# A change to a kernel

A Trainium2 kernel in raw Bass. Each change is traced through the code before it is run; then its result is given, and at the end why.

## The inputs

From the reference program:

~~~python
D_MODEL = 2048
BATCH = 1
SEQ = 256
DEPTH = 2
CHUNK = 64
N_LEFT_CHUNKS = 8
BAND = (N_LEFT_CHUNKS + 1) * CHUNK
A_HEADS = 16
A_HEAD_DIM = 64
A_WIDTH = A_HEADS * A_HEAD_DIM
MAX_REL = 128
N_REL = 2 * MAX_REL + 1
S5_WIDTH = D_MODEL // 2
S5_GROUP = 16
S5_GROUPS = S5_WIDTH // S5_GROUP
S5_STATE = 64
DT_MIN = 0.001
DT_MAX = 0.1
C_HEADS = 16
C_HEAD_DIM = 128
C_WIDTH = C_HEADS * C_HEAD_DIM
Q_BLOCK = 128
EVEN_MIX = A_WIDTH + S5_WIDTH
W_IN_EVEN = 3 * A_WIDTH + S5_WIDTH + A_WIDTH + S5_WIDTH
W_IN_ODD = 3 * C_WIDTH + C_WIDTH + C_HEADS
N_EVEN = (DEPTH + 1) // 2
N_ODD = DEPTH // 2
EPS = 1e-6
N_EVEN_2 = (DEPTH + 1) // 2
N_ODD_2 = DEPTH // 2
NORM_EPS = 1e-6
NEG_INF = -1e30
FORCE_SCORE = 1e30
TINY = 1e-30
D_A = D_MODEL
A_DK = 128
A_HEADS_2 = D_A // 128
A_DV = D_A // A_HEADS_2
A_QK = A_HEADS_2 * A_DK
A_CHUNK = 64
D_B = D_MODEL
B_HEADS = 16
B_DH = D_B // B_HEADS
B_KV = 4
B_HPG = B_HEADS // B_KV
B_KVW = B_KV * B_DH
CMP_LEN = 32
CMP_STRIDE = 16
SEL_LEN = 64
def setup_inputs(seed=0):
    out = dict(first_inputs(seed))
    for name, value in second_inputs(seed + 1).items():
        if name != "x":
            out[name + "_2"] = value
    return out
def setup_inputs(seed=0):
    import zlib
    import numpy as np
    out = dict(_drawn_inputs(seed))
    spreads = {}
    factors = {'norm_even_g': 3.808,
     's5_lambda_re': 64.0,
     's5_lambda_im': 33.88,
     's5_log_dt': 34.128,
     's5_b_re': 47.48,
     's5_b_im': 48.336,
     's5_c_re': 47.368,
     's5_c_im': 48.808,
     'w_glu': 3.265,
     'b_glu': 33.26,
     'norm_odd_g': 8.0}
    for name, (base, spread) in spreads.items():
        noise = np.random.default_rng([zlib.crc32(name.encode()), seed]).standard_normal(out[name].shape)
        drawn = base * np.exp(spread * noise) if base else spread * noise
        out[name] = __import__('jax').numpy.asarray(drawn.astype(out[name].dtype))
    for name, factor in factors.items():
        out[name] = (out[name] * factor).astype(out[name].dtype)
    return out
~~~

## The kernel

This version passes the check below. Parts that the changes do not touch are left out, as marked.

~~~python
from contextlib import ExitStack
import math
import numpy as np
import concourse.bass as bass
from concourse import mybir
F32 = mybir.dt.float32
U32 = mybir.dt.uint32
ALU = mybir.AluOpType
ACT = mybir.ActivationFunctionType
AX_X = mybir.AxisListType.X
P = 128
T = 256
D = 2048
KT = D // P
# ... lines 15 to 22 left out
HEADS = 16
# ... lines 24 to 52 left out
def columns(spec):
    out, at = {}, 0
    for name, width in spec:
        out[name] = (at, width)
        at += width
    return out, at
PARAMS, N_PARAMS = columns([
    ("g_even", KT), ("g_odd", KT), ("g_final", KT), ("g_even2", KT), ("g_odd2", KT), ("g_final2", KT),
    ("lam_re", 32), ("lam_im", 32), ("log_dt", 32), ("d_skip", PAIRS), ("b_glu", PAIRS),
    ("b_forget", 1), ("lb", HEADS), ("gain", HEADS), ("pe_k", CMP_LEN), ("pe_v", CMP_LEN),
    ("rg", RGB * 16)])
RG_COLS = dict(w=0, b=4, ba=5, bi=6, lam=7)
# ... lines 65 to 71 stand in the diff
        self.base, self.n, self.i, self.per = 0, 0, 0, 0
    def mark(self, instruction):
        instruction.then_inc(self.sem, 1)
        self.n += 1
        return instruction
    def settle(self):
        self.eng.wait_ge(self.sem, self.base + self.i * self.per + self.n)
# ... lines 79 to 83 left out
class Load:
    def __init__(self, slot, src, width, freed, others=0):
        self.slot, self.src, self.width, self.freed, self.others = slot, src, width, freed, others
class Phase:
    def __init__(self, turns, units, loads, scratch=()):
        self.turns, self.units, self.loads, self.scratch = turns, units, loads, scratch
class Fast:
    def __init__(self, ph, pairs, kh, first, one_set=False):
        self.ph, self.pairs, self.kh, self.first, self.one_set = ph, pairs, kh, first, one_set
# ... lines 93 to 96 left out
def plan(phases):
    units = 0
# ... lines 99 to 124 left out
def program(nc, a, out):
    with ExitStack() as ctx:
        def sb(name, shape, dt=F32):
            return ctx.enter_context(nc.sbuf_tensor(name, shape, dt))
        def signal(name):
            s = ctx.enter_context(nc.semaphore(name))
            signals.append(s)
            return s
        signals = []
        psum = ctx.enter_context(nc.psum_tensor("psum", [P, 8, 512], F32))
        bank = [psum[:, n, :] for n in range(8)]
# ... lines 136 to 141 left out
        def pcol(name, a0=0, width=None):
            c, w = PARAMS[name]
            return par[:, c + a0:c + a0 + (w - a0 if width is None else width)]
        def ccol(name, a0=0, width=None):
            c, w = CONSTS[name]
            return con[:, c + a0:c + a0 + (w - a0 if width is None else width)]
        ident, ones = ccol("ident"), ccol("ones")
        ssq = sb("ssq", [P, T])
        rstd = sb("rstd", [P, T])
# ... lines 151 to 167 left out
        wide_a = sb("wide_a", [P, 8, T])
# ... lines 169 to 183 left out
        def tiles(name, n):
            return lambda i: a[name][ds(i, 1), n].rearrange("a p n -> (a p) n")
        even1 = Phase(PAIRS, 6, [Load(n, tiles("w_even1", n), SLOT, n + 1) for n in range(4)] +
                      [Load(6, None, 0, 6, 2)] +
                      [Load(n, tiles("w_even1", n), SLOT, n + 1) for n in range(4, 6)])
        glu = Phase(1, 8, [Load(n, tiles("w_glu", n), SLOT, 2 * n + 2) for n in range(4)])
        def four(name, slots):
# ... lines 191 to 197 stand in the diff
        hgrn = Phase(HEADS, 14, [Load((0, 1, 2, 4)[n], tiles("w_hgrn", n), SLOT, (6, 7, 13, 14)[n]) for n in range(4)],
                     (3,))
        gates = Phase(1, 1, [Load(3, tiles("w_gates", 0), KT * 3 * HEADS + P - 3 * HEADS, 1)])
        cmp_in = Phase(GROUPS, 2, [Load((5, 6)[n], tiles("w_cmp_in", n), SLOT, n + 1) for n in range(2)])
        cmp_w1 = Phase(1, 4, [Load((4, 2, 3, 6)[n], tiles("w_cmp1", n), SLOT, n + 1) for n in range(4)] +
                       [Load(9, tiles("w_cmp2", 0), 2 * P, 4)])
        nsa = Phase(GROUPS, 42, [Load(n % 4, tiles("w_nsa", n), SLOT, 7 * (n // 2) + 6 + n % 2) for n in range(12)],
                    (5, 6))
        out3 = Phase(8, 14, four("w_out3", (0, 1, 2, 3)), (5, 6, 8, 9))
        rg = Phase(RGB, 14, [Load(n, tiles("w_rg", n), SLOT, (6, 7, 13, 14)[n]) for n in range(4)] +
                   [Load(7, tiles("w_rgg", 0), 8 * P, 11)])
        first, rest = four("w_out4", (0, 1, 2, 3)), [Load(8 + n, tiles("w_out4b", n), 8 * P, 7 * n + 7)
                                                     for n in range(2)]
        out4 = Phase(4, 14, [first[0], first[1], rest[0], first[2], first[3], rest[1]])
        phases = plan([even1, glu, out1, forget, odd1, out2, hgrn, cmp_in, gates, cmp_w1, nsa, out3,
# ... lines 213 to 216 left out
        fast_odd = Fast(odd1, tuple((2 * n, 2 * n + 1, None) for n in range(4)), 8, 8, True)
# ... lines 218 to 223 left out
        def at(slot, c0, c1):
            if slot < RING:
                return ring[:, slot, c0:c1]
            if slot == 7:
                return ring[:, 6, HALF_SLOT + c0:HALF_SLOT + c1]
            return mix_flat[:, (20, 24)[slot - 8] * T + c0:(20, 24)[slot - 8] * T + c1]
# ... lines 230 to 265 left out
        sums_odd = [sums_in(mix_flat[:, 0:4 * 8 * P], 8)[:, f] for f in range(4)]
# ... lines 267 to 276 left out
        q_two, k_two, v_two, z_two, gate_two = w2, w5, w8, w6[:, 0, :, :], w6[:, 1, :, :]
# ... lines 278 to 283 left out
        raw, raw_last = mix[:, 16:32, :], mix[:, 0:16, :]
# ... lines 285 to 287 left out
        used = ctx.enter_context(nc.semaphore("used"))
# ... lines 289 to 293 left out
        def done(ph, i, unit):
            return ph.base + i * ph.units + unit
        def wait_load(pe, ph, i, n):
            ld = ph.loads[n]
            pe.wait_ge(landed[ld.slot], ld.land0 + i * ld.land_per)
        def tile(ph, n, t):
            return at(ph.loads[n].slot, t * P, (t + 1) * P)
        squares = signal("squares")
        ssq_ready = signal("ssq_ready")
        sum_ready = signal("sum_ready")
        rms_guess = signal("rms_guess")
# ... lines 305 to 310 stand in the diff
        sq_ready = signal("sq_ready")
        x_final = signal("x_final")
        sums_made, forms_made = signal("sums_made"), signal("forms_made")
        first_read, later_read = signal("first_read"), signal("later_read")
        q_ready, k_ready, v_ready = signal("q_ready"), signal("k_ready"), signal("v_ready")
        s_ready = signal("s_ready")
# ... lines 317 to 334 left out
        f_in, f_ln, f_cum, ck_ready = (signal(n) for n in ("f_in", "f_ln", "f_cum", "ck_ready"))
        cum_made = signal("cum_made")
# ... lines 337 to 366 left out
        nc_ = sb("neg_cum", [16, T])
        fl = wide_a[0:16, 0:4, :]
# ... lines 369 to 386 left out
        def after(n):
            return n + CREDIT
# ... lines 389 to 396 left out
        def _(sp):
            def fill(ph, ld, i, first):
# ... lines 399 to 412 left out
                else:
                    back, unit = ld.free_later
                    sp.wait_ge(used, ph.base + (i + back) * ph.units + unit)
                sp.dma_start(at(ld.slot, 0, ld.width), ld.src(i)).then_inc(landed[ld.slot], 16)
# ... lines 417 to 440 left out
        def _(pe):
# ... lines 442 to 450 left out
            def values(ph, i, n, dst, units=1):
# ... lines 452 to 456 left out
                mm.then_inc(used, units)
            def norm(out_n):
                pe.wait_ge(ssq_ready, after(out_n + 1))
                pe.matmul(bank[7][:, 0:T], ones, ssq[:, :], start=True, stop=False)
                pe.wait_ge(tail_squared, after(2 * out_n + 2))
                pe.matmul(bank[7][:, 0:T], ones, sq[:, 1, :], start=False, stop=True).then_inc(sum_ready, 1)
            def norm_pair(out_n):
                pe.wait_ge(ssq_ready, after(out_n + 1))
# ... lines 465 to 477 stand in the diff
                        pe.wait_ge(squares, after(k // 4 + 1))
                    mm = pe.matmul(bank[7][:, 0:T], ones, mix[:, k, :], start=k == 0, stop=k == KT - 1)
                mm.then_inc(sum_ready, 1)
            def block_products(f, i, q, act, sums, sums_needed, late=None, banks_free=(), hooks=(), begun=0,
                               tokens_out=False, last_form=None):
# ... lines 483 to 486 left out
                def run(unit, dst, weight, tokens, new, k0=0, k1=kh):
                    for j in range(k0, k1):
                        stationary, moving = (tokens(j), weight(j)) if tokens_out else (weight(j), tokens(j))
                        mm = pe.matmul(dst, stationary, moving, start=new and j == 0,
# ... lines 491 to 504 left out
                pe.wait_ge(first_read, after(2 * g))
# ... lines 506 to 511 left out
                pe.wait_ge(later_read, after(5 * g - 1))
                run(2, second, form(0), lambda j: sums[1][:, j], True, 0, upto)
                pe.wait_ge(later_read, after(5 * g))
# ... lines 515 to 530 left out
                pe.wait_ge(later_read, after(5 * g + 1))
                run(4, second, block(2), lambda j: sums[2][:, j], False)
                pe.wait_ge(first_read, after(2 * g + 1))
# ... lines 534 to 537 left out
                pe.wait_ge(later_read, after(5 * g + 2))
                run(6, second, form(2), lambda j: act(1, j, later), False)
                pe.wait_ge(sums_made, after(sums_needed))
                pe.wait_ge(later_read, after(5 * g + 3))
# ... lines 542 to 643 left out
            unscaled(lambda k: tile(even1, 0, k), bank[0][:, 0:T], raw, 0)
# ... lines 645 to 649 left out
                if b > 3:
                    pe.wait_ge(glu_t, after(b - 3))
                if b % 2 == 0:
                    wait_load(pe, glu, 0, b // 2)
                glu_block(b, 7 if b < 3 else 0, 8)
            pe.wait_ge(o_used, after(PAIRS))
# ... lines 656 to 663 stand in the diff
                s_base = 2 * PAIRS
                def scores():
                    k_pair = fast_odd.number(i, 1)
                    pe.wait_ge(first_read, after(2 * k_pair + 2))
                    pe.wait_ge(later_read, after(5 * k_pair + 5))
                    for e in range(2):
                        causal_scores(bank[3 + e], k_two[:, e, :], q_two[:, e, :]).then_inc(s_ready, 1)
# ... lines 671 to 673 left out
                def mix_values():
                    v_pair = fast_odd.number(i, 2)
                    pe.wait_ge(o_used, after(PAIRS + i))
                    pe.wait_ge(first_read, after(2 * v_pair + 2))
                    pe.wait_ge(later_read, after(5 * v_pair + 5))
                    for e in range(2):
                        pe.wait_ge(pt_used, after(s_base + 2 * i + e + 1))
                        o = bank[7][:, e * T:(e + 1) * T]
                        pe.matmul(o, v_two[:, e, 0:P], probT[:, e, 0:T], start=True, stop=False)
# ... lines 683 to 694 stand in the diff
                block_products(fast_odd, i, 1, of_h, sums_odd, 12)
                block_products(fast_odd, i, 2, of_h, sums_odd, 12, None, (), ((3, scores),), 0, True)
                block_products(fast_odd, i, 3, of_h, sums_odd, 12, None, (),
                               ((3, lambda: turn(0)), (4, lambda: turn(1)), (6, mix_values)))
            two_heads(0, True)
            with pe.Fori(1, TWO_HEADS) as i:
# ... lines 701 to 732 left out
            def attend(j):
                v_pair = fast_h.number(j, 1)
                pe.wait_ge(att_ready, after(j + 1))
                pe.wait_ge(first_read, after(2 * v_pair + 2))
                pe.wait_ge(later_read, after(5 * v_pair + 5))
# ... lines 738 to 755 left out
            def head(i, first, second=False):
                f_pair = fast_h.number(i, 0)
                if first:
# ... lines 759 to 766 left out
                    pe.wait_ge(first_read, after(2 * f_pair + 2))
                    values(hgrn, 0, 2, bank[0])
                    pe.wait_ge(later_read, after(5 * f_pair + 5))
# ... lines 770 to 785 left out
            pe.wait_ge(first_read, after(2 * last_pair + 2))
# ... lines 787 to 789 left out
            pe.wait_ge(later_read, after(5 * last_pair + 5))
# ... lines 791 to 833 left out
            def all_read(i, q):
                g = fast_nsa.number(i, q)
                pe.wait_ge(first_read, after(2 * g + 2))
                pe.wait_ge(later_read, after(5 * g + 5))
# ... lines 838 to 885 left out
            def rg_block(i, first):
# ... lines 887 to 897 left out
                def plain(n, dst, units):
# ... lines 899 to 901 left out
                    mm.then_inc(used, units)
# ... lines 903 to 920 left out
        def _(s):
            st = Steps(s, step_sem["act"])
            def norm(n, loaded=True):
                if not loaded:
                    st.mark(s.activation(unused[:, :], ccol("ones", 0, 1), ACT.Abs_reciprocal_sqrt))
                st.settle()
                s.wait_ge(sum_ready, after(n + 1))
                s.activation(rstd[:, :], bank[7][:, 0:T], ACT.Abs_reciprocal_sqrt, bias=ccol("eps"), scale=1.0 / D)\
                    .then_inc(rms_guess, 1)
            def norm_pair():
# ... lines 931 to 933 left out
                s.activation(rstd[:, :], nv, ACT.Abs_reciprocal_sqrt).then_inc(rms_guess, 1)
                s.wait_ge(final_mean, after(1))
                s.activation(sq[:, 0, :], ssq[:, :], ACT.Abs_reciprocal_sqrt).then_inc(final_guess, 1)
            def keep_raw(block, g, dst):
                s.activation(dst, block, ACT.Copy, scale=g).then_inc(raw_ready, 1)
            def first_reads(f, i, q, dst, added=None, between=None):
                n_pair = f.number(i, q)
                s.wait_ge(used, done(f.ph, i, 7 * q + 1))
                s.wait_ge(later_read, after(5 * n_pair - 1))
                s.activation(kept, bank[f.bank(q)][:, 0:P], ACT.Copy).then_inc(first_read, 1)
                if between is not None:
                    between()
                s.wait_ge(used, done(f.ph, i, 7 * q + 5))
                if added is not None:
                    s.wait_ge(x_added, after(added))
                s.activation(dst[:, 0, 0:P], bank[f.bank(q)][:, 0:P], ACT.Copy).then_inc(first_read, 1)
            def block_reads(f, turns, first, x_before, tail=None, g=None, x_raw=None, scaled=None,
                            between=None):
# ... lines 952 to 960 left out
                def turn(n, final, between=None):
                    i = first + n
                    for q in range(2):
# ... lines 964 to 967 left out
                        if final and q:
                            for c in range(2):
# ... lines 970 to 978 left out
                                if scaled is not None:
                                    square = s.activation(sq_scaled[:, c, :], one(x, k), ACT.Square,
                                                          scale=scaled[:, k])
# ... lines 982 to 1003 left out
            s.activation(s5t[:, 0, :], pcol("log_dt"), ACT.Exp).then_inc(s5_act, 1)
            s.wait_ge(sp_in, after(1))
            st.mark(s.activation(rgt[:, 1, :], rgt[:, 0, :], ACT.Exp, scale=-1.0))
            s.activation(lbt[:, 1, :], lbt[:, 0, :], ACT.Exp).then_inc(sp_exp, 1)
            s.wait_ge(s5_mid, after(1))
            s.activation(s5[:, 0, 0:32], s5t[:, 1, :], ACT.Exp).then_inc(s5_act, 1)
# ... lines 1010 to 1019 left out
            with s.Fori(0, PAIRS) as i:
                s.wait_ge(used, done(even1, i, 1))
                s.wait_ge(first_scaled, after(1))
                s.wait_ge(y_used, after(i))
                s.activation(uT[:, :], bank[0][:, 0:T], ACT.Copy).then_inc(u_ready, 1)
                s.wait_ge(used, done(even1, i, 2))
                s.activation(qT[:, :], bank[1][:, 0:T], ACT.Copy, scale=64 ** -0.5).then_inc(q_ready, 1)
# ... lines 1027 to 1033 left out
                s.wait_ge(used, done(even1, i, 3))
                s.activation(kT[:, :], bank[0][:, 0:T], ACT.Copy).then_inc(k_ready, 1)
                s.wait_ge(used, done(even1, i, 4))
                s.activation(vN[:, :], bank[1][:, 0:T], ACT.Copy).then_inc(v_ready, 1)
# ... lines 1038 to 1041 left out
                s.wait_ge(used, done(even1, i, 5))
                s.activation(gate[:, :], bank[0][:, 0:T], ACT.Tanh, scale=0.5).then_inc(za_tanh, 1)
                for e in range(2):
                    s.wait_ge(pt_ready, after(2 * i + e + 1))
                    s.activation(probT[:, e, :], bank[HEAD_BANKS[e]][:, 0:384], ACT.Copy).then_inc(pt_used, 1)
                s.wait_ge(used, done(even1, i, 6))
                s.activation(sq[:, 0, :], bank[1][:, 0:T], ACT.Tanh, scale=0.5).then_inc(zb_tanh, 1)
                s.wait_ge(gelu_in, after(i + 1))
                s.activation(sq[:, 1, :], w4[:, 1, :], ACT.Tanh, scale=GELU_S).then_inc(gelu_t, 1)
            for b in range(8):
                s.wait_ge(used, done(glu, 0, b + 1))
                s.wait_ge(glu_mixed, after(b - 1))
                s.activation(sq[:, b % 2, :], bank[GLU_BANKS[b % 4]][:, 0:T], ACT.Tanh, bias=bgh[:, b:b + 1], scale=0.5)\
# ... lines 1055 to 1068 stand in the diff
                    exps(score[:, e, :], prob[:, e, :], [nmax[:, e, t:t + 1] for t in range(2)],
                         [psums[:, e, t:t + 1] for t in range(2)], P ** -0.5).then_inc(e_ready, 1)
                z_pair = fast_odd.number(i, 3)
                s.wait_ge(used, done(odd1, i, 22))
                s.wait_ge(later_read, after(5 * z_pair - 1))
                s.activation(kept, bank[0][:, 0:P], ACT.Copy).then_inc(first_read, 1)
                for e in range(2):
                    s.wait_ge(pt_ready, after(2 * PAIRS + 2 * i + e + 1))
                    s.activation(probT[:, e, :], bank[5 + e][:, 0:384], ACT.Copy).then_inc(pt_used, 1)
                s.wait_ge(used, done(odd1, i, 26))
                s.activation(z_two[:, 0, 0:P], bank[0][:, 0:P], ACT.Copy).then_inc(first_read, 1)
                s.wait_ge(first_read, after(2 * z_pair + 2))
                s.wait_ge(later_read, after(5 * z_pair + 5))
                s.activation(gate_two, z_two, ACT.Tanh, scale=0.5).then_inc(z_tanh, 1)
# ... lines 1083 to 1086 left out
            block_reads(fast2, 4, 0, 8, 1, g_both, raw_last, pcol("g_final"))
            norm_pair()
            def gate_of(j):
                g_pair = fast_h.number(j, 1)
                s.wait_ge(first_read, after(2 * g_pair + 2))
                s.wait_ge(later_read, after(5 * g_pair + 5))
                s.wait_ge(hq_used, after(j + 1))
                s.activation(gate[:, :], value_gate[:, 1, :], ACT.Tanh, scale=0.5).then_inc(hg_tanh, 1)
            def mixed(j):
                s.wait_ge(ht_ready, after(j + 1))
                s.activation(mix[:, ds(j, 1), :].rearrange("p a t -> p (a t)"), bank[4][:, 0:T], ACT.Copy,
                             scale=lbt[:, 3, ds(j, 1)]).then_inc(h_mixed, 1)
# ... lines 1099 to 1123 left out
            def guess_of():
                st.settle()
                s.activation(stat[:, 2, :, 0], stat[:, 1, :, 0], ACT.Exp, scale=-0.5).then_inc(ho_guess, 1)
            def forget_exp(i):
                s.wait_ge(hf_in, after(i + 1))
                s.activation(w2[:, 1, :], w2[:, 0, :], ACT.Exp, scale=-1.0).then_inc(hf_exp, 1)
            def query_gate(i):
                s.wait_ge(later_read, after(5 * fast_h.number(i, 0) + 5))
                s.wait_ge(hg_used, after(i))
                s.activation(gate[:, :], fq[:, 1, :], ACT.Tanh, scale=0.5).then_inc(hq_tanh, 1)
            def forget_logs(i):
                s.wait_ge(hf_split, after(i + 1))
                st.mark(s.activation(w8[:, 0, :], w4[:, 0, :], ACT.Ln))
                s.activation(w8[:, 1, :], w4[:, 1, :], ACT.Ln, scale=1.0 / SPLIT).then_inc(hf_ln, 1)
# ... lines 1138 to 1142 left out
            def decays_high(i):
                s.wait_ge(span_ready, after(12 * i + 12))
                s.activation(wide_b[:, 4:8, :], wide_a[:, 4:8, :], ACT.Exp).then_inc(decay_ready, 1)
            def first_head():
# ... lines 1147 to 1150 left out
                s.wait_ge(used, done(hgrn, 0, 8))
                s.activation(value_gate[:, 0, :], bank[0][:, 0:T], ACT.Copy).then_inc(first_read, 2)
                decays_low(0)
                s.wait_ge(used, done(hgrn, 0, 14))
                s.activation(value_gate[:, 1, :], bank[1][:, 0:T], ACT.Copy).then_inc(later_read, 5)
# ... lines 1156 to 1158 left out
            def head(i, second):
# ... lines 1160 to 1167 left out
                def between():
# ... lines 1169 to 1188 left out
            def keep_inputs(i):
                for n in range(2):
                    s.wait_ge(used, done(cmp_in, i, n + 1))
                    s.activation(wide_b[:, ds(i + 4 * n, 1), :].rearrange("p a t -> p (a t)"), bank[n][:, 0:T],
                                 ACT.Copy).then_inc(ckv_ready, 1)
# ... lines 1194 to 1197 left out
            s.wait_ge(used, done(gates, 0, 1))
# ... lines 1199 to 1201 left out
            for n in range(2):
                s.wait_ge(used, done(cmp_w1, 0, 2 * n + 2))
# ... lines 1204 to 1206 left out
            def keep_turned(i, e):
# ... lines 1208 to 1210 left out
                for b in range(2):
                    s.activation(probT[:, b, :], bank[5 + b][:, 0:384], ACT.Copy).then_inc(pt_used, 1)
# ... lines 1213 to 1221 left out
            def gates_of(i, q, heads):
                g = fast_nsa.number(i, q)
                s.wait_ge(first_read, after(2 * g + 2))
                s.wait_ge(later_read, after(5 * g + 5))
                for e in heads:
                    s.wait_ge(z_used, after(g_base + 4 * i + e - 1))
                    s.activation(head_gate[e % 2][:, :], zs[e // 2][:, e % 2, :], ACT.Tanh, scale=0.5).then_inc(z_tanh, 1)
            def keep_compressed():
                s.wait_ge(c_out, after(1))
                s.activation(Kc[:, :], bank[4][:, 0:GROUPS * NCMP], ACT.Copy).then_inc(c_kept, 1)
# ... lines 1232 to 1254 left out
            def root(i):
                s.wait_ge(rg_v, after(i + 1))
                s.activation(w6[:, 0, :, :], w3[:, :, :], ACT.Sqrt, scale=0.25).then_inc(rg_s, 1)
            def rg_block(i, first):
# ... lines 1259 to 1262 left out
                if not first:
                    first_reads(fast_rg, i, 0, xpad[:, :, 4:T + 4], None, lambda: root(i - 1))
                    s.wait_ge(used, done(rg, i, 8))
                    s.wait_ge(later_read, after(5 * z_pair - 1))
                    s.activation(kept, bank[3][:, 0:P], ACT.Copy).then_inc(first_read, 1)
# ... lines 1268 to 1274 left out
                s.activation(w5[:, :, :], w5[:, :, :], ACT.Exp, scale=-1.0).then_inc(rg_log, 1)
                s.wait_ge(rg_mixed, after(i))
                if not first:
                    s.wait_ge(used, done(rg, i, 12))
                    s.activation(z_rg[:, 0, 0:P], bank[3][:, 0:P], ACT.Copy).then_inc(first_read, 1)
# ... lines 1280 to 1286 left out
                s.wait_ge(first_read, after(2 * z_pair + 2))
                s.wait_ge(later_read, after(5 * z_pair + 5))
                s.activation(z_gate, z_rg, ACT.Tanh, scale=0.5).then_inc(rgg_tanh, 1)
# ... lines 1290 to 1297 left out
        def _(g):
# ... lines 1299 to 1302 left out
            with g.Fori(0, PAIRS) as i:
                for t in range(4):
# ... lines 1305 to 1307 left out
                    g.tensor_tensor(states5(t, 1), w9[:, 0, :], w8[:, 1, :], ALU.subtract).then_inc(state_ready, 1)
            g.wait_ge(con_in, 16)
            g.wait_ge(cum_made, after(1))
            g.dma_start(cum_row, nc_[:, :]).then_inc(cum_out, 16)
            g.wait_ge(cum_out, 16)
            rows = cum_row.rearrange("(e n) t -> n e t", e=2)
            g.dma_start(cum_two, rows[0:1].to_broadcast([P, 2, T])).then_inc(cum_in, 16)
# ... lines 1315 to 1323 left out
            with g.Fori(0, TWO_HEADS - 1) as i:
                masks(i)
                g.wait_ge(ck_ready, after(4 * i + 4))
                g.dma_start(cum_two, rows[ds(i + 1, 1)].to_broadcast([P, 2, T])).then_inc(cum_in, 16)
            masks(TWO_HEADS - 1)
            def high_spans(i):
# ... lines 1330 to 1338 left out
                g.tensor_tensor(dv[:, :, 0, :], last, bv[:, :, 0, :], ALU.subtract).then_inc(span_ready, 1)
# ... lines 1340 to 1390 left out
        def _(v):
            st = Steps(v, step_sem["dve"])
            def then(instruction):
                st.mark(instruction)
                st.settle()
# ... lines 1396 to 1413 left out
            def scale(x_raw, first=None):
                for k, n in ((0, 1), (1, 1), (2, 2), (4, 2), (6, 2), (8, 4), (12, 4)):
                    v.tensor_tensor(h[:, k:k + n, :], x_raw[:, k:k + n, :],
                                    rstd[:, :].unsqueeze(1).to_broadcast([P, n, T]), ALU.mult).then_inc(h_ready, n)
                    if k == 6 and first is not None:
                        v.wait_ge(used, done(first, 0, 1))
                        v.tensor_tensor(bank[0][:, 0:T], bank[0][:, 0:T], rstd[:, :], ALU.mult)\
                            .then_inc(first_scaled, 1)
            def sums(dst, lo, hi, before, only=range(4)):
                at_ = lambda x, n: x[:, :, n * P:(n + 1) * P]
                for n in only:
                    if n == 0:
                        ins = v.tensor_tensor(dst[0], at_(lo, 1), at_(hi, 1), ALU.add)
                    elif n == 1:
                        v.wait_ge(sums_made, after(before + 1))
                        ins = v.tensor_tensor(dst[1], dst[0], at_(lo, 0), ALU.subtract)
                    elif n == 2:
                        ins = v.tensor_tensor(dst[2], at_(lo, 1), at_(lo, 0), ALU.subtract)
                    else:
                        v.wait_ge(sums_made, after(before + 2))
                        ins = v.tensor_tensor(dst[3], at_(hi, 0), dst[1], ALU.subtract)
                    ins.then_inc(sums_made, 1)
            def three_forms(f, i, q, first=False):
# ... lines 1437 to 1439 left out
                if not first:
                    v.wait_ge(used, done(f.ph, i, 7 * q - 4))
# ... lines 1442 to 1454 left out
            def fourth_form(f, i, q, first=False):
# ... lines 1456 to 1459 left out
                if not first:
                    v.wait_ge(used, done(f.ph, i, 7 * q - 1))
# ... lines 1462 to 1470 left out
            def first_sum(f, i, q):
                g = f.number(i, q)
                v.wait_ge(used, done(f.ph, i, 7 * q + 2))
                v.wait_ge(first_read, after(2 * g + 1))
                v.wait_ge(later_read, after(5 * g))
                v.tensor_tensor(part_b, bank[f.bank(q) + 1][:, 0:P], kept, ALU.add).then_inc(later_read, 1)
            def two_sums(f, i, q, dst):
                g = f.number(i, q)
                second, third = (bank[f.bank(q) + n][:, 0:P] for n in (1, 2))
                v.wait_ge(used, done(f.ph, i, 7 * q + 4))
                v.tensor_tensor(part_c, second, kept, ALU.add).then_inc(later_read, 1)
                v.wait_ge(later_read, after(5 * g + 2))
                v.tensor_tensor(dst[:, 1, P:T], third, part_c, ALU.add).then_inc(later_read, 1)
            def three_sums(f, i, q, dst):
                first_sum(f, i, q)
                two_sums(f, i, q, dst)
            def fourth_sum(f, i, q, dst):
                v.wait_ge(used, done(f.ph, i, 7 * q + 6))
                v.tensor_tensor(dst[:, 0, P:T], bank[f.bank(q) + 1][:, 0:P], kept, ALU.add).then_inc(later_read, 1)
            def fifth_sum(f, i, q, dst):
                v.wait_ge(used, done(f.ph, i, 7 * q + 7))
                v.tensor_tensor(dst[:, 1, 0:P], bank[f.bank(q) + 2][:, 0:P], part_b, ALU.add).then_inc(later_read, 1)
            def combine(f, i, q, more, block, tail, between=None, scaled=False, final=False, early=None):
# ... lines 1494 to 1514 left out
                if final:
                    v.wait_ge(first_read, after(2 * g + 2))
                    v.wait_ge(later_read, after(5 * g + 4))
# ... lines 1518 to 1524 left out
                    v.wait_ge(later_read, after(5 * g + 5))
# ... lines 1526 to 1533 left out
                v.wait_ge(first_read, after(2 * g + 2))
                v.wait_ge(later_read, after(5 * g + 5))
# ... lines 1536 to 1579 left out
            v.tensor_tensor(g_both[:, :], pcol("g_final"), pcol("g_even2"), ALU.mult).then_inc(g_made, 1)
# ... lines 1581 to 1583 left out
            v.tensor_tensor(lbt[:, 0, :], pcol("lb"), pcol("lb"), ALU.subtract).then_inc(sp_in, 1)
# ... lines 1585 to 1616 left out
            for k in range(KT):
                if k % 4 == 0:
                    v.wait_ge(x_in[k // 4], 16)
                v.tensor_scalar(raw[:, k, :], x[:, k, :], pcol("g_even", k, 1), None, ALU.mult).then_inc(raw_ready, 1)
# ... lines 1621 to 1653 left out
            with v.Fori(0, PAIRS) as i:
# ... lines 1655 to 1695 left out
                for e in range(2):
                    bias = ring[:, 6, 512 + e * T:768 + e * T]
# ... lines 1698 to 1728 left out
                st.settle()
# ... lines 1730 to 1734 left out
            for b in range(8):
# ... lines 1736 to 1741 left out
                    fourth_form(fast1, 0, 0, True)
                if b % 4 == 3:
                    v.wait_ge(used, glu.base)
                    v.wait_ge(glu_mixed, after(b + 1))
                    sums([m[:, b - 3:b + 1, :] for m in sums1], mix[:, b - 3:b + 1, :], mix[:, b + 5:b + 9, :], b - 3)
            add_out(fast1, 4, 0, 0)
# ... lines 1748 to 1771 stand in the diff
                    three_sums(fast_odd, i, 0, q_two)
                    three_forms(fast_odd, i, 1)
# ... lines 1774 to 1781 stand in the diff
                three_sums(fast_odd, i, 2, v_two)
                v.wait_ge(ck_ready, after(4 * i + 4))
                for e in range(2):
                    v.wait_ge(s_ready, after(base + e + 1))
                    apart(v)
                    masked_max(bank[3 + e], forget_mask[:, e, :], score[:, e, :],
                               [stat[:, 0, t, e:e + 1] for t in range(2)])
                    st.settle()
                    v.tensor_scalar(nmax[:, e, :], stat[:, 0, :, e], -P ** -0.5, None, ALU.mult).then_inc(m_ready, 1)
                three_forms(fast_odd, i, 3)
                fourth_sum(fast_odd, i, 2, v_two)
# ... lines 1793 to 1796 left out
                fifth_sum(fast_odd, i, 2, v_two)
                fourth_form(fast_odd, i, 3)
                three_sums(fast_odd, i, 3, z_two)
# ... lines 1800 to 1828 left out
            def from_raw(ph, unit, dst, src, sem, times):
                v.wait_ge(used, done(ph, 0, unit))
                v.tensor_tensor(dst, src[:, 0:T], rstd[:, :], ALU.mult).then_inc(sem, times)
            def forget_in(i, raw=False):
                f_pair = fast_h.number(i, 0)
                v.wait_ge(first_read, after(2 * f_pair + 2))
                if not raw:
                    v.wait_ge(later_read, after(5 * f_pair + 4))
# ... lines 1837 to 1852 left out
                v.tensor_tensor_scan(w5[:, 1, :], ccol("chunk"), w5[:, 0, :], 0.0, ALU.mult, ALU.add)\
# ... lines 1854 to 1911 left out
            def two_forms(i, q, first=False):
# ... lines 1913 to 1916 left out
                else:
                    v.wait_ge(used, done(hgrn, i, 7 * q - 4))
# ... lines 1919 to 1921 left out
                v.tensor_tensor(t2, b22, t1, ALU.subtract).then_inc(forms_made, 2)
            def new_block():
                (b11, b21, b12, b22), _ = pieces(fast_h, 0)[0]
                v.tensor_tensor(b12, b12, b22, ALU.subtract).then_inc(block_made, 1)
            def last_form(i):
                v.wait_ge(used, done(hgrn, i, 6))
                (b11, b21, b12, b22), (t2, t1, t4) = pieces(fast_h, 1)[0]
                v.tensor_tensor(t4, b21, t2, ALU.subtract).then_inc(last_form_made, 1)
            def value_block(i):
                (b11, b21, b12, b22), _ = pieces(fast_h, 1)[0]
                v.wait_ge(forms_made, after(2 * fast_h.number(i, 1) + 2))
                v.tensor_tensor(b12, b12, b22, ALU.subtract).then_inc(value_block_made, 1)
            def first_pair_last(i):
                v.wait_ge(forms_made, after(2 * fast_h.number(i, 0) + 2))
                v.wait_ge(used, done(hgrn, i, -1))
                (b11, b21, b12, b22), (t2, t1, t4) = pieces(fast_h, 0)[0]
                v.tensor_tensor(t4, b21, t2, ALU.subtract).then_inc(first_pair_form, 1)
# ... lines 1939 to 2021 left out
            v.tensor_tensor(t2, b22, t1, ALU.subtract).then_inc(forms_made, 1)
            for n in range(2):
# ... lines 2024 to 2027 left out
                if n == 0:
                    then(v.tensor_tensor(b12, b12, b22, ALU.subtract))
                    v.wait_ge(used, done(cmp_w1, 0, 1))
# ... lines 2031 to 2127 left out
            def convolve(i):
                x_pair = fast_rg.number(i, 0)
                v.wait_ge(first_read, after(2 * x_pair + 2))
                v.wait_ge(later_read, after(5 * x_pair + 5))
# ... lines 2132 to 2223 left out
def shape_constants():
    c = np.zeros((P, N_CONSTS), np.float32)
    def put(name, value):
        at, width = CONSTS[name]
        c[:, at:at + width] = value
    put("half_pi", math.pi / 2)
    put("ident", np.eye(P))
    put("ones", 1.0)
    q = np.arange(P)[:, None]
    far = np.concatenate([q - np.arange(P)[None, :], P + q - np.arange(T)[None, :]], 1)
    put("alibi", np.where(far >= 0, -far, FAR))
    put("causal", np.where(far >= 0, 0.0, NEG))
    last = CMP_STRIDE * np.arange(NCMP)[None, :] + CMP_LEN - 1
    far = np.concatenate([q - last, P + q - last], 1)
    put("alibi_c", np.where(far >= 0, -far, np.where(far[:, [0, NCMP]].repeat(NCMP, 1) >= 0, FAR, 0.0)))
    put("seen_c", far >= 0)
    put("slopes", 2.0 ** (-8.0 * np.arange(1, HEADS + 1) / HEADS))
    put("time", np.arange(T))
    key, query = np.arange(P)[:, None] % TB, np.arange(TB)[None, :]
    levels = []
    for lv in range(NEAR - 1):
        m = 1 << lv
        levels.append((key // (2 * m) == query // (2 * m)) & (key // m % 2 == 0) & (query // m % 2 == 1))
    levels.append(key == query)
# ... lines 2248 to 2253 stand in the diff
        return np.reshape(v, (width, P)).T
    def cut(w, first, width=P):
        b = w[:, first:first + width]
        return b.reshape(-1, P, width).transpose(1, 0, 2).reshape(P, -1)
    def series(w, firsts):
        return np.stack([np.stack([cut(w, f) for f in turn]) for turn in firsts])
    def packed(w, blocks, ktiles, turns):
        b = np.stack([cut(w, P * n) for n in range(blocks)])
        b = b.reshape(turns, blocks // turns, P, ktiles, P).transpose(0, 1, 3, 2, 4)
        b = b.reshape(turns, -1, TILES, P, P).transpose(0, 1, 3, 2, 4)
        return np.ascontiguousarray(b.reshape(turns, -1, P, TILES * P))
    par = np.zeros((P, N_PARAMS), np.float32)
    def put(name, value):
        at, width = PARAMS[name]
        par[:, at:at + width] = value
    put("g_even", col(i["norm_even_g"][0], KT))
    put("g_odd", col(i["norm_odd_g"][0], KT))
    put("g_final", col(i["final_norm_g"], KT))
    put("g_even2", col(i["norm_w_2"][0], KT))
# ... lines 2273 to 2291 left out
    bc = np.zeros((PAIRS, P, 4, P), np.float32)
# ... lines 2293 to 2302 left out
    halves = i["odd_w_out_2"][0].reshape(RGB, 2, P, D).transpose(1, 0, 2, 3)
    most, rest = (halves[:, s].reshape(-1, D) for s in (slice(0, 8), slice(8, RGB)))
    we, wo, w2 = i["w_in_even"][0], i["w_in_odd"][0], i["even_w_in_2"][0]
    out = dict(
        xT=np.ascontiguousarray(i["x"][0].T).reshape(KT, P, T), params=par, consts=shape_constants(),
        rel=np.ascontiguousarray(rel), s5_bc=bc.reshape(PAIRS, P, 4 * P),
        w_even1=series(we, [[3072 + P * n, P * n, 1024 + P * n, 2048 + P * n, 4096 + P * n, 5120 + P * n]
# ... lines 2310 to 2316 stand in the diff
        w_hgrn=series(w2, [[2048 + P * n, P * n, 4096 + P * n, 6144 + P * n] for n in range(HEADS)]),
        w_gates=np.pad(cut(w2, 13312, 48), ((0, 0), (0, P - 48)))[None, None],
        w_cmp_in=series(w2, [[10240 + P * n, 10752 + P * n] for n in range(GROUPS)]),
        w_cmp1=np.stack([i[f"cmp_w1_{c}_2"][0].reshape(2, TILES, P, P)[half].transpose(1, 0, 2).reshape(P, -1)
                         for c in "kv" for half in range(2)])[None],
        w_cmp2=np.concatenate([i["cmp_w2_k_2"][0], i["cmp_w2_v_2"][0]], 1)[None, None],
# ... lines 2323 to 2325 left out
        w_out3=np.concatenate([blocks(half) for half in i["even_w_out_2"][0].reshape(2, D, D)]),
        w_rg=series(i["odd_w_in_2"][0], [[256 * n, 256 * n + P, 2560 + 256 * n, 2560 + 256 * n + P]
                                         for n in range(RGB)]),
        w_rgg=np.stack([i["rg_w_a_2"][0], i["rg_w_i_2"][0]], 1)
        .reshape(RGB, 2, 2, P, 2, P).transpose(0, 3, 1, 4, 2, 5).reshape(RGB, 1, P, 8 * P),
        w_out4=blocks(most),
        w_out4b=blocks(rest).reshape(4, 2, 2, P, 4 * P).transpose(0, 1, 3, 2, 4).reshape(4, 2, P, 8 * P),
    )
    return {k: np.ascontiguousarray(v) for k, v in out.items()}
# ... lines 2335 to 2344 left out
~~~

## The check

Each version is built for the chip and then run in the instruction-level simulator with its race detector on. The run must end, and the outputs must be finite and agree with the reference within bounds. A version can fail by a data race, a semaphore race, a deadlock, NaN or inf, wrong values, a read of memory that it has not written, or a refusal by the build. The simulator fills memory that was never written with NaN and refuses most reads of bytes that still belong to an earlier tile. The race detector takes semaphore waits and drains, with what follows from them, as order. Queue order serves between TensorE's matmuls and transposes, except in the row-tile case below; on another engine it does not order a compute instruction's write after an earlier compute instruction's read, whatever the distance. It also counts as data races, when nothing orders them, two engines on one PSUM bank and 32-partition quadrant, reads included; two matmuls from different row tiles of one tiling mode into one bank and quadrant; and two Pool instructions in which different Q7 cores both read or both write the same 16 partitions, the cores being counted from each operand's start partition. A wait on an engine's compute instruction covers its earlier compute instructions. Most reads of SBUF or PSUM bytes last written under another tensor's name are refused, padding included.

## Change 1, to the kernel above

~~~diff
--- before.py
+++ after.py
@@ -65,7 +65,7 @@
 CONSTS, N_CONSTS = columns([
     ("half_pi", 1), ("eps", 1), ("ident", P), ("ones", P), ("alibi", 384), ("causal", 384), ("alibi_c", 2 * NCMP),
     ("seen_c", 2 * NCMP), ("slopes", HEADS), ("time", T), ("level", NEAR * TB),
-    ("chunk", T)])
+    ("chunk", T), ("pick", HEADS)])
 class Steps:
     def __init__(self, eng, sem):
         self.eng, self.sem = eng, sem
@@ -191,7 +191,7 @@
             return [Load(slots[n], tiles(name, n), SLOT, (6, 7, 13, 14)[n]) for n in range(4)]
         pairs4 = ((0, 1, None), (2, 3, None))
         out1 = Phase(4, 14, four("w_out1", (0, 1, 2, 3)), (5, 6))
-        forget = Phase(1, 1, [Load(7, tiles("w_forget", 0), KT * HEADS, 1)])
+        forget = Phase(1, 0, [Load(7, tiles("w_forget", 0), KT * 2 * HEADS, 7)])
         odd1 = Phase(TWO_HEADS, 28, [Load(n % 4, tiles("w_odd1", n), SLOT, 7 * (n // 2) + 6 + n % 2) for n in range(8)],
                      (5, 6))
         out2 = Phase(4, 14, four("w_out2", (0, 1, 2, 3)), (5, 6))
@@ -305,6 +305,7 @@
         raw_ready, first_scaled = signal("raw_ready"), signal("first_scaled")
         tail_added, tail_squared = signal("tail_added"), signal("tail_squared")
         g_made = signal("g_made")
+        f_parts, f_kept, f_sum = signal("f_parts"), signal("f_kept"), signal("f_sum")
         pair_mean, final_mean, final_guess = signal("pair_mean"), signal("final_mean"), signal("final_guess")
         h_ready = signal("h_ready")
         x_added = signal("x_added")
@@ -465,13 +466,13 @@
                 pe.matmul(bank[7][:, 0:T], ones, ssq[:, :], start=True, stop=True)
                 pe.matmul(bank[7][:, T:2 * T], ones, square_sum[:, 0, :], start=True, stop=True)\
                     .then_inc(sum_ready, 1)
-            def unscaled(stationary, dst, x_raw, raw_from, between=None, place=4):
+            def unscaled(stationary, dst, x_raw, raw_from, between=None, place=4, units=1):
                 for k in range(KT):
                     pe.wait_ge(raw_ready, after(raw_from + k + 1))
                     mm = pe.matmul(dst, stationary(k), x_raw[:, k, :], start=k == 0, stop=k == KT - 1)
                     if between is not None and k == place:
                         between()
-                mm.then_inc(used, 1)
+                mm.then_inc(used, units)
             def norm_of_squares():
                 for k in range(KT):
                     if k % 4 == 0:
@@ -656,8 +657,16 @@
             pe.wait_ge(glu_t, after(5))
             out_proj(fast1, 4, 0, range(8), range(8, 16), sums1, 8, (4, glu_mixed, after(8), 4, 1),
                      ((glu_t, after(7)),))
+            wait_load(pe, odd1, 0, 0)
+            pe.wait_ge(first_read, after(2 * fast_odd.first))
+            unscaled(lambda k: tile(odd1, 0, k), bank[3][:, 0:T], raw, KT, lambda: norm(0), 4, 6)
             wait_load(pe, forget, 0, 0)
-            unscaled(lambda k: at(7, k * HEADS, (k + 1) * HEADS), bank[6][0:HEADS, 0:T], raw, KT, lambda: norm(0))
+            for k in range(KT):
+                t = k % 4
+                mm = pe.matmul(bank[6][32 * t:32 * t + 32, 0:T], at(7, 2 * k * HEADS, 2 * (k + 1) * HEADS), raw[:, k, :],
+                               start=k < 4, stop=k >= KT - 4)
+                if k >= KT - 4:
+                    mm.then_inc(f_parts, 1)
             def of_h(half, j, cols):
                 return h[:, 8 * half + j, cols]
             def two_heads(i, first):
@@ -683,12 +692,14 @@
                         mm = pe.matmul(o[:, P:T], v_two[:, e, P:T], probT[:, e, T:T + P], start=False, stop=True)
                     mm.then_inc(o_ready, 1)
                 if first:
-                    for e in range(2):
-                        wait_load(pe, odd1, 0, e)
-                        for k in range(KT):
-                            mm = pe.matmul(bank[3 + e][:, 0:T], tile(odd1, e, k), raw[:, k, :], start=k == 0,
-                                           stop=k == KT - 1)
-                        mm.then_inc(used, 1 if e else 6)
+                    wait_load(pe, odd1, 0, 1)
+                    pe.wait_ge(later_read, after(5 * fast_odd.first))
+                    for k in range(KT):
+                        mm = pe.matmul(bank[4][:, 0:T], tile(odd1, 1, k), raw[:, k, :], start=k == 0, stop=k == KT - 1)
+                    mm.then_inc(used, 1)
+                    pe.wait_ge(f_kept, after(1))
+                    pe.matmul(bank[6][0:HEADS, T:2 * T], ccol("pick"), wide_a[:, 4, :], start=True, stop=True)\
+                        .then_inc(f_sum, 1)
                     pe.wait_ge(h_ready, after(2 * KT))
                 else:
                     block_products(fast_odd, i, 0, of_h, sums_odd, 12)
@@ -1055,14 +1066,20 @@
                     .then_inc(glu_t, 1)
             block_reads(fast1, 4, 0, 0, 0, pcol("g_odd"), raw)
             norm(1)
-            s.wait_ge(f_in, after(1))
-            st.mark(s.activation(fl[:, 2, :], fl[:, 1, :], ACT.Exp, scale=-1.0))
-            st.settle()
-            s.activation(fl[:, 3, :], fl[:, 2, :], ACT.Ln, bias=ccol("ones", 0, 1)[0:16, :]).then_inc(f_ln, 1)
+            s.wait_ge(f_parts, after(4))
+            s.activation(wide_a[:, 4, :], bank[6][:, 0:T], ACT.Copy).then_inc(f_kept, 1)
+            def forget_log():
+                s.wait_ge(f_in, after(1))
+                st.mark(s.activation(fl[:, 2, :], fl[:, 1, :], ACT.Exp, scale=-1.0))
+                st.settle()
+                s.activation(fl[:, 3, :], fl[:, 2, :], ACT.Ln, bias=ccol("ones", 0, 1)[0:16, :]).then_inc(f_ln, 1)
             def two_heads(i, first):
                 if not first:
                     first_reads(fast_odd, i, 0, q_two)
-                first_reads(fast_odd, i, 1, k_two)
+                if first:
+                    first_reads(fast_odd, i, 1, k_two, None, forget_log)
+                else:
+                    first_reads(fast_odd, i, 1, k_two)
                 first_reads(fast_odd, i, 2, v_two)
                 for e in range(2):
                     s.wait_ge(m_ready, after(2 * PAIRS + 2 * i + e + 1))
@@ -1748,24 +1765,27 @@
             rms(1)
             scale(raw)
             v.wait_ge(h_ready, after(2 * KT))
-            sums(sums_odd, h[:, 0:8, :], h[:, 8:16, :], 8)
-            v.wait_ge(used, done(forget, 0, 1))
-            then(v.tensor_tensor(fl[:, 0, :], bank[6][0:HEADS, 0:T], rstd[0:HEADS, :], ALU.mult))
-            then(v.tensor_scalar(fl[:, 0, :], fl[:, 0, :], pcol("b_forget")[0:16, :], None, ALU.add))
-            v.scalar_tensor_tensor(fl[:, 1, :], fl[:, 0, :], -1.0, fl[:, 0, :], ALU.mult, ALU.max).then_inc(f_in, 1)
+            sums(sums_odd, h[:, 0:8, :], h[:, 8:16, :], 8, range(2))
             v.sem_inc(forms_made, 2)
             three_forms(fast_odd, 0, 1)
+            sums(sums_odd, h[:, 0:8, :], h[:, 8:16, :], 8, range(2, 4))
             for e in range(2):
                 v.wait_ge(used, done(odd1, 0, 6 + e))
                 copied = v.tensor_tensor(q_two[:, e, :], bank[3 + e][:, 0:T], rstd[:, :], ALU.mult)
                 copied.then_inc(later_read if e else first_read, 5 if e else 2)
+            first_sum(fast_odd, 0, 1)
             fourth_form(fast_odd, 0, 1)
-            v.wait_ge(f_ln, after(1))
-            then(v.tensor_scalar(fl[:, 1, :], fl[:, 0, :], 0.0, None, ALU.min))
-            then(v.tensor_tensor(fl[:, 2, :], fl[:, 3, :], fl[:, 1, :], ALU.subtract))
-            then(v.tensor_scalar(fl[:, 2, :], fl[:, 2, :], P ** 0.5, None, ALU.mult))
-            v.tensor_tensor_scan(nc_[:, :], ccol("ones", 0, 1)[0:16, :].to_broadcast([16, T]), fl[:, 2, :], 0.0,
-                                 ALU.mult, ALU.add).then_inc(cum_made, 1)
+            v.wait_ge(f_sum, after(1))
+            then(v.tensor_tensor(fl[:, 0, :], bank[6][0:HEADS, T:2 * T], rstd[0:HEADS, :], ALU.mult))
+            then(v.tensor_scalar(fl[:, 0, :], fl[:, 0, :], pcol("b_forget")[0:16, :], None, ALU.add))
+            v.scalar_tensor_tensor(fl[:, 1, :], fl[:, 0, :], -1.0, fl[:, 0, :], ALU.mult, ALU.max).then_inc(f_in, 1)
+            def forget_sums():
+                v.wait_ge(f_ln, after(1))
+                then(v.tensor_scalar(fl[:, 1, :], fl[:, 0, :], 0.0, None, ALU.min))
+                then(v.tensor_tensor(fl[:, 2, :], fl[:, 3, :], fl[:, 1, :], ALU.subtract))
+                then(v.tensor_scalar(fl[:, 2, :], fl[:, 2, :], P ** 0.5, None, ALU.mult))
+                v.tensor_tensor_scan(nc_[:, :], ccol("ones", 0, 1)[0:16, :].to_broadcast([16, T]), fl[:, 2, :], 0.0,
+                                     ALU.mult, ALU.add).then_inc(cum_made, 1)
             def two_heads(i, first, last):
                 base = 2 * PAIRS + 2 * i
                 if not first:
@@ -1774,8 +1794,12 @@
                     fourth_sum(fast_odd, i, 0, q_two)
                     fifth_sum(fast_odd, i, 0, q_two)
                     fourth_form(fast_odd, i, 1)
-                three_sums(fast_odd, i, 1, k_two)
+                if not first:
+                    first_sum(fast_odd, i, 1)
+                two_sums(fast_odd, i, 1, k_two)
                 three_forms(fast_odd, i, 2)
+                if first:
+                    forget_sums()
                 fourth_sum(fast_odd, i, 1, k_two)
                 fifth_sum(fast_odd, i, 1, k_two)
                 fourth_form(fast_odd, i, 2)
@@ -2248,6 +2272,7 @@
     put("level", np.concatenate(levels, 1))
     put("chunk", np.arange(T) % CHUNK != 0)
     put("eps", EPS)
+    put("pick", np.tile(np.eye(2 * HEADS)[:, 0:HEADS], (4, 1)))
     return c
 def lay_out(i):
     def col(v, width):
@@ -2310,7 +2335,8 @@
                             for n in range(PAIRS)]),
         w_glu=packed(i["w_glu"][0], 8, 8, 1),
         w_out1=blocks(i["w_out_even"][0]),
-        w_forget=cut(wo, 8192, HEADS)[None, None],
+        w_forget=np.pad(cut(wo, 8192, HEADS).reshape(P, KT, HEADS), ((0, 0), (0, 0), (0, HEADS)))
+        .reshape(1, 1, P, -1),
         w_odd1=series(wo, [[D * m + P * (n + TWO_HEADS * e) for m in range(4) for e in range(2)]
                            for n in range(TWO_HEADS)]),
         w_out2=blocks(i["w_out_odd"][0]),
~~~

### Trace

1. Diff, in order.
 - CONSTS gains `pick` (16 columns, last).
 - `forget` becomes 0 units, with a load in slot 7 of `KT * 2 * HEADS` = 512 columns, freed at 7.
 - New semaphores are f_parts, f_kept and f_sum.
 - `unscaled` takes `units`.
 - PE: head-0 q goes to bank 3 first (+6 on `used`), then 16 forget matmuls into four quadrants of bank 6. In `two_heads(0)`, the bank 4 product comes next, then the `pick` matmul into bank 6 columns T:2T.
 - ACT: copies bank 6 to `wide_a[:, 4, :]`. The exp/ln pair moves into `between` of the first k read.
 - DVE: `sums` is split, `first_sum` is hoisted, the forget input moves later and the scan moves into `forget_sums`.
 - Host: `pick` values and padded `w_forget`.

2. Do the layouts match? `cut(wo, 8192, 16)` is [P, 16·16], reshaped to (P, 16, 16) and padded to (P, 16, 32), so each row holds 512 values. The PE reads `at(7, 32k, 32k+32)`: k=0 takes 0:32, k=7 takes 224:256, k=15 takes 480:512. All were loaded. Columns 16..31 of each block are zero.

3. Does the accumulation keep its bits? t = k % 4. k=0..3 start quadrants 0..3, k=4..11 accumulate, and k=12..15 stop. Each output has M=32 and starts at 32t. The Trainium skill's PSUM page says that `first_mm` clears the bank only on the written quadrants, so k=1's start leaves quadrant 0 alone. These are column tiles with full 128-row contraction, not different row tiles, so sharing bank 6 is legal.

4. Is the reduction right? Partition 32t+h holds head h's partial over k ≡ t mod 4. `pick` is four stacked copies of eye(32)[:, 0:16], hence [128, 16]. `pick.T @ wide_a[:, 4, :]` adds the four partials for each head. Rows 16..31 meet zero rows of `pick`, and they hold finite zeros. The output [16, 256] sits in columns 256..511 of the same bank. Its start clears bits only after the old data has been copied, and that data is not needed again.

5. Bank 6 conflicts? The last four matmuls each add 1 to f_parts; ACT waits `after(4)` and copies. The PE waits `f_kept after(1)` before `pick`, and DVE waits `f_sum after(1)` before reading. The later transposes into bank 5+e follow e_ready, which needs m_ready, and DVE increments that after its bank 6 read. Every pair is ordered.

6. May q overwrite bank 3 early? fast_odd.first is 8, so the PE waits first_read ≥ 16+CREDIT, meaning both ACT reads of all eight out1 pairs. DVE's sums read only bank+1 and bank+2. If the last out1 pair used banks 3,4,5, bank 3 is read by ACT alone. Bank 4 waits later_read ≥ 40+CREDIT, every out1 DVE read. If that pair lay in banks 0,1,2, the preceding pair's reads are covered as well. Both cases close.

7. `used` arithmetic. forget has 0 units, so forget.base = odd1.base. The first product gives 6, the second 7, and pair 1 starts at 8. DVE's `6 + e` waits read exactly these. Freed=7 on slot 7 means used ≥ base+7, reached by a PE instruction issued after all forget matmuls, and matmuls complete in program order. Slot 0 is freed at 6, right after its only reader. How `plan` treats a freed value above the units is in left-out lines.

8. The removed `v.wait_ge(used, done(forget, 0, 1))` preceded `three_forms(fast_odd, 0, 1)`. On `used`, that call now waits only `done(odd1, 0, 3)`, met by the bank 3 product's +6, while forget matmuls still read slot 7 = `ring[:, 6, HALF_SLOT:]`. Do the forms reach there? The odd scratch is (5, 6). `pieces` yields three forms, and with kh=8 each is 8·P = 1024 columns, 3072 in total. Laid out from slot 5 that fills slot 5 and the lower half of slot 6, leaving slot 7 clear. The placement is in left-out lines, so this stays a residual risk rather than a finding.

9. Pair 1 (g=9), ACT: `kept` waits later_read ≥ 5·9-1 = 44. Out1 gives 40 and the bank 4 copy adds 5, so 45. It then sets first_read 19 (16+2+1). DVE's `first_sum` waits used 9, first_read 19 and later_read 45, all reachable. Its rewrite of part_b follows the old fifth sum through later_read 40.

10. Is there a cycle through f_in? ACT after `kept` waits for f_in. DVE reaches it through `first_sum`, `fourth_form` (used 6) and f_sum. The PE issues `pick` before pair 1, needing f_kept, which ACT raises after `norm(1)` and before `two_heads`. f_sum thus precedes everything in pair 1. `forget_log` needs nothing further, so f_ln arrives before ACT waits used 12. DVE's `two_sums` waits used 11: PE unit 4 needs later_read 5g+1 = 46, given by `first_sum`. Then `three_forms(0, 2)` waits used 10 and `forget_sums` waits f_ln. No loop.

11. Are the sums ready? `range(2)` makes sums 9 and 10; `range(2, 4)` waits for `before + 2` = 10 and gives 12, before the q copies. Pair 1 can need all 12 without waiting on a later DVE step.

12. Gate buffers. fl covers slices 0..3 and `wide_a[:, 4, :]` is separate, written by ACT before `f_kept` and read by the PE. Earlier users of slice 4 are left out, but f_parts follows the whole even phase on the PE. `forget_sums` rewrites fl 1 and 2 only after f_ln, which covers ACT's reads of both. After DVE's `rms(1)`, rstd is not rewritten until out2.

13. cum_made comes before DVE's `ck_ready` wait, because `forget_sums` precedes v's `three_sums`. The Pool DMA and masks can therefore proceed. `pick` is the last column group of the consts, so it lands with the load behind `ident` and `ones`, which DVE waits for (`con_in`) before its loop over PAIRS. Growth is 64 bytes per partition.

14. Weighing: the printed lines show values preserved and every new bank 6 access ordered. The riskiest new access is the forget read of slot 7 beside `three_forms`, closed as far as visible by three forms of 1024 columns. Bank 6 is closed by `pe.wait_ge(f_kept, after(1))`. The remaining doubt is the unseen form placement and `plan`. The forecast is a pass.

Verdict before the run: it passes the check (chance of passing: 77 in 100).

### Result

The version passed the check. It also gave the right result on a Trainium2 chip.

## Why change 1 passed

A near version failed with a data race:

~~~text
PsumBankConflict: PSUM bank conflict (core 0): PE WRITE(psum) and the earlier Activation READ(psum) both use PSUM bank 3, partitions 0-31, and nothing orders them: the earlier instruction is Activation instruction #177 and engine PE is only synchronized with Activation instructions through #176.
Prior Instruction I-7214 : ACT Activation wait:S[x_added]>=19 out=[dt.float32@w3_set:[[512, 128], [1, 128]]] in=[dt.float32@psum_set+1536:[[4096, 128], [1, 128]], 0, 1, 0] func=ActivationFunctionType.Copy  update:S[first_read]++1
[cut]
~~~

From that version to this one:

~~~diff
--- before.py
+++ after.py
@@ -659,4 +659,5 @@
                      ((glu_t, after(7)),))
             wait_load(pe, odd1, 0, 0)
+            pe.wait_ge(first_read, after(2 * fast_odd.first))
             unscaled(lambda k: tile(odd1, 0, k), bank[3][:, 0:T], raw, KT, lambda: norm(0), 4, 6)
             wait_load(pe, forget, 0, 0)
@@ -693,4 +694,5 @@
                 if first:
                     wait_load(pe, odd1, 0, 1)
+                    pe.wait_ge(later_read, after(5 * fast_odd.first))
                     for k in range(KT):
                         mm = pe.matmul(bank[4][:, 0:T], tile(odd1, 1, k), raw[:, k, :], start=k == 0, stop=k == KT - 1)
@@ -1067,12 +1069,16 @@
             s.wait_ge(f_parts, after(4))
             s.activation(wide_a[:, 4, :], bank[6][:, 0:T], ACT.Copy).then_inc(f_kept, 1)
-            s.wait_ge(f_in, after(1))
-            st.mark(s.activation(fl[:, 2, :], fl[:, 1, :], ACT.Exp, scale=-1.0))
-            st.settle()
-            s.activation(fl[:, 3, :], fl[:, 2, :], ACT.Ln, bias=ccol("ones", 0, 1)[0:16, :]).then_inc(f_ln, 1)
+            def forget_log():
+                s.wait_ge(f_in, after(1))
+                st.mark(s.activation(fl[:, 2, :], fl[:, 1, :], ACT.Exp, scale=-1.0))
+                st.settle()
+                s.activation(fl[:, 3, :], fl[:, 2, :], ACT.Ln, bias=ccol("ones", 0, 1)[0:16, :]).then_inc(f_ln, 1)
             def two_heads(i, first):
                 if not first:
                     first_reads(fast_odd, i, 0, q_two)
-                first_reads(fast_odd, i, 1, k_two)
+                if first:
+                    first_reads(fast_odd, i, 1, k_two, None, forget_log)
+                else:
+                    first_reads(fast_odd, i, 1, k_two)
                 first_reads(fast_odd, i, 2, v_two)
                 for e in range(2):
~~~

The easiest place to break was the reuse of bank 3. Out1's last pair ends with ACT's second read of that bank, `s.activation(dst[:, 0, 0:P], bank[f.bank(q)][:, 0:P], ACT.Copy)`, which the PE's own last block products do not wait for.

In the kernel before the change, the forget product ran in bank 6 first, and `norm(0)` inside it waited for `ssq_ready`. That wait likely put bank 3 after the read; some of those lines are left out. Now `unscaled(..., bank[3][:, 0:T], ..., lambda: norm(0), 4, 6)` comes first, and its k = 0 matmul precedes `norm(0)` at k = 4. `pe.wait_ge(first_read, after(2 * fast_odd.first))` closes this: 2·8 = 16 covers both reads of eight pairs.

The near version lacked it. The message names that read (`psum_set+1536`, `first_read`++) as Activation #177, with the PE synchronized only through #176. The rule is in the check and in the skill's PSUM page: two engines on one bank and quadrant must be ordered.

`pe.wait_ge(later_read, after(5 * fast_odd.first))` guards bank 4 alike. The near version's early ACT wait on `f_in` also looks cyclic, since DVE's `first_sum` needs ACT's kept read and precedes `f_in`; the message shows only the race, so this is read from the code. `forget_log` sits after that read.

The trace in hindsight. The forecast was right. Step 6 decided it: it asked whether q may overwrite bank 3 early and closed that with first_read 16 plus CREDIT. Step 10 correctly found no loop through f_in. Steps 7 and 8 rested partly on left-out lines: how `plan` treats a freed value of 7 in a phase with 0 units, and where the forms lie beside slot 7. Step 12 left earlier users of `wide_a` slice 4 unseen. The pass settles these for the check, and the chip run gave the right result.

To carry over. When a product is moved ahead of work that contained a wait, check that the first write to its PSUM bank still waits for the last read by each other engine, since a wait placed inside its loop after the first matmul comes too late.
